# A change to a kernel

A Trainium2 kernel in raw Bass. Each change is traced through the code before it is run; then its result is given, and at the end why.

## The inputs

From the reference program:

~~~python
D_MODEL = 1024
BATCH = 1
SEQ = 512
DEPTH = 2
PLE_DIM = 256
ROPE_THETA = 500000.0
MAX_POS_OFFSET = 4096
A_HEAD_DIM = 64
A_HEADS = D_MODEL // (2 * A_HEAD_DIM)
A_ROT = A_HEAD_DIM // 4
A_PATTERNS = ((128, 1), (512, 4), (2048, 16))
B_HEADS = D_MODEL // 128
B_Q_LORA = 3 * D_MODEL // 8
B_KV_LORA = D_MODEL // 4
B_NOPE = 64
B_ROPE = 32
B_V = 64
C_HEAD_DIM = 64
C_HEADS = D_MODEL // (2 * C_HEAD_DIM)
C_ROT = C_HEAD_DIM // 4
D_FF = 256 * math.ceil(8 * D_MODEL / 3 / 256)
CONV_WIDTH = 3
Q_BLOCK = 128
LN_EPS = 1e-5
RMS_EPS = 1e-6
NEG_INF = -1e30
N_AB = (DEPTH + 1) // 2
N_C = DEPTH // 2
ALPHA = (2 * DEPTH) ** 0.25
BETA = (8 * DEPTH) ** -0.25
A_WIDTH = A_HEADS * A_HEAD_DIM
AB_IN = 3 * A_WIDTH + B_Q_LORA + B_KV_LORA + B_ROPE
AB_MIX = A_WIDTH + B_HEADS * B_V
C_QK = C_HEADS * 2 * C_HEAD_DIM
C_MIX = C_HEADS * 2 * C_HEAD_DIM
N_BRANCH = 4
BRANCH_WIDTH = D_MODEL // N_BRANCH
HEAD_DIM = 64
NSA_HEADS = BRANCH_WIDTH // HEAD_DIM
NSA_CMP_LEN = 32
def setup_inputs(seed=0):
    out = dict(first_inputs(seed))
    for name, value in second_inputs(seed + 1).items():
        if name != "x":
            out[name + "_2"] = value
    return out
def setup_inputs(seed=0):
    import zlib
    import numpy as np
    out = dict(_drawn_inputs(seed))
    spreads = {}
    factors = {'ab_q_norm': 8.0,
     'ab_kv_norm': 8.0,
     'c_subln': 8.0,
     'ffn_conv_b': 7.645,
     'cmp_pos_2': 5.358,
     'cmp_b1_2': 21.996,
     'cmp_b2_2': 8.0}
    for name, (base, spread) in spreads.items():
        noise = np.random.default_rng([zlib.crc32(name.encode()), seed]).standard_normal(out[name].shape)
        drawn = base * np.exp(spread * noise) if base else spread * noise
        out[name] = __import__('jax').numpy.asarray(drawn.astype(out[name].dtype))
    for name, factor in factors.items():
        out[name] = (out[name] * factor).astype(out[name].dtype)
    return out
~~~

## The kernel

This version passes the check below. Parts that the changes do not touch are left out, as marked.

~~~python
import math
from contextlib import ExitStack
import numpy as np
import concourse.bass as bass
from concourse import mybir
F32 = mybir.dt.float32
F32R = mybir.dt.float32r
BF16 = mybir.dt.bfloat16
I32 = mybir.dt.int32
ALU = mybir.AluOpType
ACT = mybir.ActivationFunctionType
AX_X = mybir.AxisListType.X
P = 128
S = 512
D = 1024
KD = D // P
ST = S // P
DEPTH = 2
HD = 64
# ... lines 20 to 51 left out
    for layer in range(DEPTH):
# ... lines 53 to 60 left out
    for layer in range(DEPTH):
# ... lines 62 to 205 left out
        for lo in range(0, P, width):
# ... lines 207 to 232 left out
    for lo in range(0, P, B_ROPE):
# ... lines 234 to 245 left out
    for lo in (0, HD):
# ... lines 247 to 290 left out
    for layer in range(DEPTH):
# ... lines 292 to 304 left out
    for layer in range(DEPTH):
# ... lines 306 to 320 left out
def build(nc, dram, out):
    ctx = ExitStack()
    with ctx:
        def sb(name, shape, dt=F32):
            return ctx.enter_context(nc.sbuf_tensor(name, shape, dt))
        def sem(name):
            return ctx.enter_context(nc.semaphore(name))
# ... lines 328 to 370 left out
        def parts(name, kb, *shape, base=region_at):
            size = 4 * int(np.prod(shape))
            return [nc.alloc_sbuf_tensor_at(f"{name}_{part}", [P, *shape], F32R, offset=base + int(1024 * kb) + i * size)
                    for i, part in enumerate(("hi", "lo"))]
        def parts_at(name, kbs, *shape):
            return [nc.alloc_sbuf_tensor_at(f"{name}_{part}", [P, *shape], F32R, offset=region_at + 1024 * kb)
                    for kb, part in zip(kbs, ("hi", "lo"))]
# ... lines 378 to 388 left out
        moving = parts("moving", 0, KD, S)
# ... lines 390 to 405 left out
        log_count = place(108, ST, S)
        cos_a, sin_a = rope_a[:, 0, :], rope_a[:, 1, :]
        cos_b, sin_b = place(116, S), place(118, S)
        qk_c = place(64, 16, S)
        v_c = place(96, ST, KD * P)
        square = place(64, KD, S)
        hid_kb = 2 * KF
        hid = parts("hid", 32, KF, S)
        conv_t = place(32 + 2 * hid_kb, 2, S)
        gelu_t = place(36 + 2 * hid_kb, 2, S)
        z_ffn = place(16, KD, S)
        square_sum, late_sum, drift, drift_sq = (place(120 + 2 * j, S) for j in range(4))
        square_late = place(0, 4, S)
        gained = parts("gained", 80, KD, S)
        p_in_t = place(40 + 2 * hid_kb, 2, S)
        p_parts = parts("p", 0, 2, S, base=prob_at)
        rope_parts = parts("rope", 4, 2, S, base=prob_at)
        sig_p = place(96, KD, S)
        kcvc = prob[:, 0, :]
        blocks_x = prob[:, 1:3, :].rearrange("p t (l n) -> p (t l) n", n=CMP_N)
        blocks = nc.alloc_sbuf_tensor_at("blocks", [P, CMP_LEN, 2, 2, CMP_N], F32R, offset=region_at + 32 * 1024)
        hid_sum = place(116.5, 2, 2 * CMP_N)
        pool_u, pool_a, pool_b = (place(32 + i * 2 * (PAD + S) / KB, 2, PAD + S) for i in range(3))
        nq = place(64, 2, S)
        ksw = place(68, 2, S)
        fqk = place(72, 4, S)
        v_s = place(80, ST, HD)
        v_w = place(81, ST, HD)
        v_f = place(82, ST, 4 * HD)
        decay_k, decay_q0 = parts("decay", 92, S)
        decay_q1 = nc.alloc_sbuf_tensor_at("decay_q1", [P, S], F32R, offset=region_at + 1024 * 96)
        cmp_p = place(98, S)
        cmp_pt = place(100, S)
        gate_sig = place(121, S)
        vc_bd = place(110, 2, P)
        hid_k = place(111, CMP_N)
        hid_v = place(111.125, 4, CMP_N)
        kc = place(111.625, CMP_N)
        gate_col = place(111.75, ST, 12)
        conv_u = place(112, 2, 2 + S)
        v_t = place(117, S)
        conv_x, conv_b = prob[:, 0:2, :], rstd
        sg = place(64, KD, S)
        sg_raw = [place(kb, S) for kb in (86, 88, 90, 102, 104, 106, 117, 119)]
        branch = parts("branch", 80, KD, S)
        sig_m = place(32, 2, N_BRANCH, S)
        acc = parts_at("acc", (48, 64), KD, S)
        full = [sem(f"slot{i}_full") for i in range(RING)]
        split_hi, split_ready = sem("split_hi"), sem("split_ready")
        hi_ready, parts_ready = sem("hi_ready"), sem("parts_ready")
        x_in = [sem(f"x_in{i}") for i in range(KD // 2)]
        hid_hi, hid_parts = sem("hid_hi"), sem("hid_parts")
        later_in, late_in, unit_set = sem("later_in"), sem("late_in"), sem("unit_set")
        half_done, block_done = sem("half_done"), sem("block_done")
        inputs_in = sem("inputs_in")
        setup_dve, setup_act = sem("setup_dve"), sem("setup_act")
        link_dve, link_act = sem("link_dve"), sem("link_act")
        v_stored = sem("v_stored")
        rope_raw, rope_split, rope_perm, roped = sem("rope_raw"), sem("rope_split"), sem("rope_perm"), sem("roped")
        rope_freed, rope_sined = sem("rope_freed"), sem("rope_sined")
        lat_raw, qb_stored, kb_stored = sem("lat_raw"), sem("qb_stored"), sem("kb_stored")
        squared, summed, std_ready, normed = sem("squared"), sem("summed"), sem("std_ready"), sem("normed")
        scored, maxed, exped, scaled = sem("scored"), sem("maxed"), sem("exped"), sem("scaled")
        turned, pt_stored, weighed, attended = sem("turned"), sem("pt_stored"), sem("weighed"), sem("attended")
        z_ready, mean_ready, centered = sem("z_ready"), sem("mean_ready"), sem("centered")
# ... lines 471 to 476 stand in the diff
        conv_mid2 = sem("conv_mid2")
        p_loaded, ple_sig, ple_term, x_ple = sem("p_loaded"), sem("ple_sig"), sem("ple_term"), sem("x_ple")
        kpe_spread = sem("kpe_spread")
        inverted, p0_scaled = sem("inverted"), sem("p0_scaled")
        c_inverse, c_spread = sem("c_inverse"), sem("c_spread")
        constants_bf = sem("constants_bf")
        stored, prepared, spread = sem("stored"), sem("prepared"), sem("spread")
        compress_step, cleared, gated = sem("compress_step"), sem("cleared"), sem("gated")
        sig_ready, merged, merge_link, x_next = sem("sig_ready"), sem("merged"), sem("merge_link"), sem("x_next")
        out_stored = sem("out_stored")
        T = {}
        T["v"] = Tally([("A", i) for i in range(4)] + [("B", i) for i in range(4)] + [("C", i) for i in range(8)])
        T["squared"], T["summed"], T["std"], T["normed"] = Tally(), Tally(), Tally(), Tally()
        for n in range(5):
            T["squared"].add(("lat", n))
        for j in range(2):
            T["summed"].add(("lat", j)), T["std"].add(("lat", j))
        for n in range(5):
            T["normed"].add(("lat", n))
        def plan_ln(i):
            for n in range(KD):
                T["squared"].add(("ln", i, n)), T["normed"].add(("ln", i, n))
            T["summed"].add(("ln", i)), T["std"].add(("ln", i))
            for n in range(1, KD if i % 2 else KD - 1):
                T["square_added"].add((i, n))
            for n in range(direct(i)):
                T["shifted"].add((i, n))
            for n in range(direct(i), KD):
                T["prescaled"].add((i, n))
        def direct(i):
            return 4 if i % 2 else 5
        T["square_added"], T["shifted"], T["prescaled"] = Tally(), Tally(), Tally()
        plan_ln(0), plan_ln(1)
        for n in range(C_HEADS):
            T["squared"].add(("C", n)), T["normed"].add(("C", n))
        for g in range(2):
            T["summed"].add(("C", g)), T["std"].add(("C", g))
        plan_ln(2), plan_ln(3)
        for i in range(DEPTH + 1):
            for n in range(KD):
                T["squared"].add(("rms", i, n)), T["normed"].add(("rms", i, n))
            T["summed"].add(("rms", i)), T["std"].add(("rms", i))
        T["parts"] = Tally([("x", 0, n) for n in range(KD)] + [("lat", n) for n in range(5)])
        for layer in range(DEPTH):
            keys = [("mix", layer, n) for n in range(KD)] + [("ln", 2 * layer, n) for n in range(KD)]
            keys += [("p", layer)] + [("ln", 2 * layer + 1, n) for n in range(KD)]
            keys += [("x", 1, n) for n in range(KD if layer == 0 else 0)]
            for key in keys:
                T["parts"].add(key)
        for layer in range(DEPTH):
            for key in [*[("gained", layer, n) for n in range(KD)], *[("h2", layer, n) for n in range(KD)], ("blocks", layer)]:
                T["parts"].add(key)
            for t in GATE_ORDER:
                T["parts"].add(("branch", layer, t))
        T["stored"], T["prepared"] = Tally(), Tally()
        for layer in range(DEPTH):
            for key in ["gsig", "fl", "ln", "gcol", "vs", "vw", "fq0", "fq1", "fk0", "fk1", "hidk", "hidv", "pool0", "pool1", "cmp_exp", "fv0", "fv1",
                        "fv2", "fv3", "cx0", "cx1", "cb0", "cb1",
                        "pm0", "pm1", "pm2", "pm3", *[f"sr{t}" for t in range(8)], *[f"sg{t}" for t in GATE_ORDER]]:
                T["stored"].add((key, layer))
            for key in ["kcvc", "small", "kskw", "vsvw", "blocks", "hid", "vc", "decay", "cmp_shift", "cmp_p", "cmp_pt", "pooled",
                        "cu0", "cu1", "convy0", "convy1"]:
                T["prepared"].add((key, layer))
        first_c = TURN_AT[("C", 0), 0]
        def blend_slot(t, c):
# ... lines 542 to 549 left out
        def both(parts, at):
            return parts[0][at], parts[1][at]
# ... lines 552 to 573 left out
        def _(pe):
# ... lines 575 to 585 left out
            def project(key, bank, rhs, ready=None, halfway=None):
                w = arrived(key)
                for k in range(KD):
# ... lines 589 to 593 left out
                    if ready:
                        pe.wait_ge(parts_ready, T["parts"][ready + (k,)])
# ... lines 596 to 599 left out
            def project_pair(first, two_banks, ready):
# ... lines 601 to 603 left out
                for k in range(KD):
# ... lines 605 to 607 left out
                    pe.wait_ge(parts_ready, T["parts"][ready + (k,)])
# ... lines 609 to 638 left out
            def tokens_values(keys, lhs, banks, width, per, ready=None):
                for i, key in enumerate(keys):
                    w = arrived(key)
                    if ready:
                        pe.wait_ge(parts_ready, T["parts"][ready + (i * per + per - 1,)])
# ... lines 644 to 750 left out
            def residual_norm(i):
# ... lines 752 to 763 left out
                if i % 2 == 0:
                    pe.wait_ge(squared, T["squared"][("ln", i, KD - 1)])
# ... lines 766 to 780 left out
            def feed_forward(i):
# ... lines 782 to 784 left out
                project_pair(n0, (psum[0][:], psum[2][:]), ("ln", i - 1))
# ... lines 786 to 837 left out
            def per_layer(layer):
                for n in range(KD):
                    if n == 0:
                        pe.wait_ge(parts_ready, T["parts"][("p", layer)])
# ... lines 842 to 844 left out
                        project_pair(AT[("plegate", layer, 0)], (psum[0][:], psum[1][:]), ("ln", 2 * layer + 1))
# ... lines 846 to 883 left out
            def mixer_b():
                pe.wait_ge(parts_ready, T["parts"][("lat", 4)])
# ... lines 886 to 973 left out
            def compress(layer, i):
                if i == 0:
                    pe.wait_ge(parts_ready, T["parts"][("blocks", layer)])
# ... lines 977 to 1107 left out
            def merge(layer):
                n0 = AT[("merge", layer, 0, 0)]
                per = N_BRANCH + 1
                with pe.Fori(0, KD // 4) as it:
                    for d in range(4):
# ... lines 1113 to 1126 left out
                        pe.wait_ge(parts_ready, T["parts"][("branch", layer, GATE_ORDER[-1])])
# ... lines 1128 to 1172 left out
        def _(act):
            linked = [0]
            def link(ins):
                linked[0] += 1
                ins.then_inc(link_act, 1)
                act.wait_ge(link_act, linked[0])
            def raw(job, dst, src, scale=1.0, bias=None):
                if bias is None:
                    ins = act.activation(dst, src, ACT.Copy, scale=scale)
                else:
                    ins = act.activation(dst, src, ACT.Identity, bias=bias, scale=scale)
                ins.then_inc(rope_raw, 1)
# ... lines 1185 to 1250 left out
                        finish(units[n // ST - 2])
                act.activation(table_in[:, 1:2], col("eps_ln"), ACT.Sqrt)
                for at in turns[-3:]:
                    copy_turned(*at)
                for u in units[-2:]:
                    finish(u)
            def load_p(layer):
                act.dma_start(p_in_t, dram["p_t"][:, layer * 2 * S:layer * 2 * S + 2 * S].rearrange(
                    "p (t s) -> p t s", t=2)).then_inc(p_loaded, 16)
            def setup():
                for i in range(KD // 2):
                    act.dma_start(x[:, 2 * i:2 * i + 2, :], dram["x_t"][:, 2 * i * S:2 * i * S + 2 * S].rearrange(
                        "p (t s) -> p t s", t=2)).then_inc(x_in[i], 16)
                for n in range(KD):
                    act.wait_ge(x_in[n // 2], 16)
                    upper(("x", 0, n), moving[0][:, n, :], x[:, n, :])
                lo = TABS["log_count"]
                act.dma_start(log_count, dram["tables"][:, lo:lo + ST * S].rearrange("p (q k) -> p q k", q=ST)).then_inc(
                    later_in, 16)
                act.dma_start(small_w[:, :], dram["small_w"]).then_inc(later_in, 16)
                act.dma_start(cmp_pos[:, :], dram["cmp_pos"]).then_inc(later_in, 16)
                act.dma_start(b2v[:, :], dram["b2v"]).then_inc(later_in, 16)
                load_p(0)
                act.nop().then_inc(sig_ready, N_BRANCH)
                act.wait_ge(setup_dve, SETUP["rest"])
                act.activation(sin_a, rest[:, 0, :], ACT.Sin)
                act.activation(sin_b, rest[:, 1, :], ACT.Sin)
                act.activation(angle[:, :, :], rest[:, :, :], ACT.Sin, scale=0.5).then_inc(setup_act, 1)
                act.wait_ge(setup_dve, SETUP["lam_sums"])
                act.activation(neg_lam[:, 2:4], neg_lam[:, 0:2], ACT.Exp).then_inc(setup_act, 1)
            def mixer_a():
                values(range(4), ("vA", 3), lambda i: v_ab[:, i, :], lambda i: psum[i])
                act.wait_ge(constants_bf, 3)
                for n in range(5):
                    act.wait_ge(block_done, done(("lat", n)))
                    act.activation(lat[:, n, :], psum[n % 4][:], ACT.Copy).then_inc(lat_raw, 1)
                    act.wait_ge(lat_raw, n + 1)
                    act.activation(lat_square[:, n, :], lat[:, n, :], ACT.Square).then_inc(squared, 1)
                act.wait_ge(block_done, done(("kpe", 0)))
                raw_upper(("kpe",), psum[1][0:B_QK, :])
                for t in range(8):
                    act.wait_ge(block_done, done(("qkA", t)))
                    raw_upper(("qkA", t), psum[t % 4][:], HD ** -0.5 if t < 4 else 1.0)
                    if t == 0:
                        deviation(("lat", 0), psum[6], Q_LORA, col("eps_rms"), 0)
                        deviation(("lat", 1), psum[7], KV_LORA, col("eps_rms"), 1)
            def mixer_b():
                act.wait_ge(block_done, done(("qup", 0)))
                for r in range(2):
                    raw_upper(("qB", r), psum[r][:], B_QK ** -0.5)
                for h in range(B_HEADS):
                    act.wait_ge(block_done, done(("qup", 1 + h // 4)))
                    bank = psum[2 + h // 2 if h < 4 else 4 + h // 2]
                    act.activation(q_b[0:B_NOPE, h, :], bank[HD * (h % 2):HD * (h % 2) + HD, :], ACT.Copy,
                                   scale=B_QK ** -0.5).then_inc(qb_stored, 1)
                act.wait_ge(block_done, done(("kvk", 0)))
                for h in range(B_HEADS):
                    act.activation(k_b[0:B_NOPE, h, :], psum[h // 2][HD * (h % 2):HD * (h % 2) + HD, :],
                                   ACT.Copy).then_inc(kb_stored, 1)
                values(range(4), ("kvv", 0), lambda i: v_ab[:, i, :], lambda i: psum[4 + i])
            def split_mix(layer, last, tiles):
                act.wait_ge(block_done, done(last))
                for n in tiles:
                    act.wait_ge(normed, T["normed"][("C", n)])
                    upper(("mix", layer, n), moving[0][:, n, :], mix[:, n, :])
# ... lines 1316 to 1321 stand in the diff
                src = z_ffn if i % 2 else z
                scaled_ahead(i)
                through_bank = range(1, 4 if i % 2 else KD - 1)
                for n in range(KD):
                    if n < direct(i):
                        act.wait_ge(shifted, T["shifted"][(i, n)])
                    else:
                        act.wait_ge(z_ready, KD * i + n + 1)
                    if n == 0:
                        dst = square_sum
                    elif n in through_bank:
                        if n >= 3:
                            act.wait_ge(square_added, T["square_added"][(i, n - 2)])
                        dst = psum[4 + n % 2][:]
                    else:
                        dst = square_late[:, n - 4, :]
                    act.activation(dst, src[:, n, :], ACT.Square).then_inc(squared, 1)
                act.wait_ge(mean_ready, i + 1)
                act.activation(drift, psum[5][:], ACT.Copy, scale=1.0 / D).then_inc(drift_ready, 1)
                act.wait_ge(drift_ready, i + 1)
                act.activation(drift_sq, drift, ACT.Square).then_inc(drift_squared, 1)
                act.wait_ge(variance, i + 1)
                act.activation(std[:, 0, :], std[:, 1, :], ACT.Sqrt, bias=col("eps_ln")).then_inc(std_ready, 1)
                name = ("ln_mix_b", "ln_ffn_b")[i % 2]
                for n in range(KD):
                    act.wait_ge(normed, T["normed"][("ln", i, n)])
                    act.activation(moving[0][:, n, :], scaled_bank(i, n), ACT.Identity,
                                   bias=col(name, KD * (i // 2) + n)).then_inc(hi_ready, 1)
            def feed_forward(i):
                layer = i // 2
                n0 = AT[("gate", layer, 0)]
                act.wait_ge(p_loaded, 16 * (layer + 1))
                upper(("p", layer), p_parts[0][:, :, :], p_in_t)
                with act.Fori(0, KF // 2) as it:
                    for par in range(2):
                        w1 = COLS["conv_w"] + layer * 3 * KF + KF + par
                        b = COLS["conv_b"] + layer * KF + par
                        act.wait_ge(block_done, 4 * it + (n0 + 2 * par + 1))
                        act.activation(conv_t[:, par, :], psum[par][:], ACT.Identity,
                                       scale=cols[:, bass.ds(2 * it + w1, 1)],
                                       bias=cols[:, bass.ds(2 * it + b, 1)]).then_inc(conv_mid, 1)
                        act.wait_ge(conv_done, 2 * it + (par + 1 + KF * layer))
                        act.activation(gelu_t[:, par, :], conv_t[:, par, :], ACT.Gelu_apprx_tanh).then_inc(gelu_done, 1)
                        act.wait_ge(hid_ready, 2 * it + (par + 3 + KF * layer))
                        act.activation(hid[0][:, 2 * it + par, :], gelu_t[:, par, :], ACT.Copy).then_inc(hid_hi, 1)
            def per_layer(layer):
                for n in range(KD):
                    act.wait_ge(block_done, done(("plegate", layer, n)))
                    act.activation(sig_p[:, n, :], psum[n % 4][:], ACT.Sigmoid).then_inc(ple_sig, 1)
                    if layer and n:
                        gain(0, n - 1)
                if layer:
                    gain(0, KD - 1)
                if layer == 0:
                    act.wait_ge(parts_ready, T["parts"][("p", 0)])
                    load_p(1)
                    for n in range(KD):
                        act.wait_ge(x_ple, n + 1)
                        upper(("x", 1, n), moving[0][:, n, :], x[:, n, :])
                else:
                    act.wait_ge(parts_ready, T["parts"][("p", 1)])
                    act.dma_start(late, dram["tables"][:, TABS["cos2"]:NTABS]).then_inc(late_in, 16)
            def heads_ab(kind):
                if kind == "A":
                    act.activation(table_in[:, 0:1], col("eps_ln"), ACT.Exp)
# ... lines 1387 to 1419 left out
            def project_second(layer):
# ... lines 1421 to 1432 left out
                for c in range(2):
                    rows = slice(HD * c, HD * c + HD)
                    ins = act.activation(blocks[rows, :, 0, c, :], blocks_x[rows], ACT.Copy)
                ins.then_inc(hi_ready, 1)
# ... lines 1437 to 1510 left out
        def _(dve):
            linked = [0]
            def link(ins):
                linked[0] += 1
                ins.then_inc(link_dve, 1)
                dve.wait_ge(link_dve, linked[0])
            def rope_first(job, bank, tile, cos, scale=1.0):
                g, rows = ROPE_AT[job], tile.shape[0]
                hi, lo = (part[0:rows, g % 2, :] for part in rope_parts)
                dve.wait_ge(rope_raw, g + 1)
                dve.scalar_tensor_tensor(out=lo, in0=bank, scalar=scale, in1=hi.bitcast(F32), op0=ALU.mult,
# ... lines 1522 to 1524 left out
            def rope_second(job, tile, sin, outs=None):
# ... lines 1526 to 1531 left out
                for out, at in outs or [(tile, slice(0, rows))]:
                    ins = dve.tensor_tensor(out, bank[at], tile[at], ALU.add)
                ins.then_inc(roped, 1)
            def rope(job, tile, rows, cos, sin, n=S, outs=None):
# ... lines 1536 to 1540 left out
                for out, at in outs or [(tile, slice(0, rows))]:
                    ins = dve.tensor_tensor(out, tile[at], tmp[at], ALU.add)
                ins.then_inc(roped, 1)
            def lower(key, pair, src):
                dve.wait_ge(hi_ready, T["parts"][key])
                dve.tensor_tensor(pair[1], src, pair[0].bitcast(F32), ALU.subtract).then_inc(parts_ready, 1)
# ... lines 1547 to 1551 left out
            def normalize(key, tiles, gains, buf, behind=None, first=None, bank=None):
# ... lines 1553 to 1557 left out
                for n, (dst, src) in enumerate(tiles):
                    if bank is not None and n >= 3:
                        dve.wait_ge(parts_ready, T["parts"][("h2", key[1], n - 3)])
# ... lines 1561 to 1609 left out
            def setup():
# ... lines 1611 to 1616 left out
                def step(ins):
                    n[0] += 1
                    ins.then_inc(setup_dve, 1)
# ... lines 1620 to 1668 left out
            def latent_norms():
                steps = []
                for j, (name, lo, hi) in enumerate((("q_norm", 0, 3), ("kv_norm", 3, 5))):
# ... lines 1672 to 1675 left out
                    for n in range(lo, hi):
# ... lines 1677 to 1679 left out
                        steps.append(scale)
                return steps
            def split_here(key, n, src):
                dve.tensor_copy(moving[0][:, n, :], src).then_inc(hi_ready, 1)
                lower(key, both(moving, np.s_[:, n, :]), src)
            def mixed_steps():
                def split(n):
                    dve.wait_ge(block_done, done(("kvv", 0)))
                    dve.wait_ge(attended, GROUP_AT[("A" if n < 4 else "B", n % 4)] + 1)
                    split_here(("mix", 0, n), n, mix[:, n, :])
                return [(0 if n < 4 else ST * (n - 3) + 4, lambda n=n: split(n)) for n in range(KD)]
            def latent_steps():
                steps = [lambda: rope_second(("qkA", 7), qk_a[:, 7, :], sin_a)]
                for n in range(5):
                    def split(n=n):
                        if n == 0:
                            dve.wait_ge(block_done, done(("qkA", 7)))
                            dve.wait_ge(normed, T["normed"][("lat", 4)])
                        split_here(("lat", n), n, lat[:, n, :])
                    steps.append(split)
                for j in range(B_HEADS // 2):
                    def spread(j=j):
                        dve.wait_ge(roped, ROPE_AT[("kpe",)] + 1)
                        dve.tensor_copy(k_b[B_NOPE:B_QK, 2 * j:2 * j + 2, :], kpe[B_NOPE:B_QK, :].unsqueeze(1).broadcast_to(
                            [B_ROPE, 2, S])).then_inc(kpe_spread, 1)
                    steps.append(spread)
                return steps
            def split_mix(layer, tiles):
                for n in tiles:
                    lower(("mix", layer, n), both(moving, np.s_[:, n, :]), mix[:, n, :])
            def heads_ab(kind):
                if kind == "A":
                    dve.wait_ge(later_in, 16 * N_LATER)
                attention([u for u in UNITS if u[0] == kind], lambda u: mix[:, (0 if u[0] == "A" else 4) + u[1], :],
                          masked=kind == "A", first=latent_steps() if kind == "A" else mixed_steps())
            def add_early(tiles, n, early, summed_all):
                ins = dve.tensor_tensor(early_sum, tiles[:, 0, :] if n == 1 else early_sum, tiles[:, n, :], ALU.add)
                if n == early - 1:
                    ins.then_inc(summed_all, 1)
                else:
                    link(ins)
            def shift(i, n):
                tiles = z_ffn if i % 2 else z
                return dve.scalar_tensor_tensor(out=tiles[:, n, :], in0=psum[6][:], scalar=-1.0 / (EARLY * P),
                                                in1=tiles[:, n, :], op0=ALU.mult, op1=ALU.add)
            def add_squares(i, n):
                dve.wait_ge(squared, T["squared"][("ln", i, n)])
                if n > 1:
                    dve.wait_ge(square_added, T["square_added"][(i, n - 1)])
                src = square_late[:, n - 4, :] if i % 2 and n >= 4 else psum[4 + n % 2][:]
                dve.tensor_tensor(square_sum, src, square_sum, ALU.add).then_inc(square_added, 1)
            def residual(i):
                layer = i // 2
                tiles = z_ffn if i % 2 else z
                def bank_of(n):
                    if i % 2 == 0:
                        dve.wait_ge(block_done, done(("mixout", layer, n)))
                        return psum[n % 4][:]
                    if n < 4:
                        dve.wait_ge(block_done, done(("down", layer, 0, KF // 2 - 1)))
                        return psum[4 + n][:]
                    if n < KD - 1:
                        dve.wait_ge(down_out, 6 * layer + n)
                    else:
                        dve.wait_ge(block_done, done(("down", layer, 1, KF // 2 - 1)))
                    return psum[n - 4][:]
                def add_product(n):
                    dve.tensor_tensor(tiles[:, n, :], bank_of(n), tiles[:, n, :], ALU.add).then_inc(z_ready, 1)
                for n in range(direct(i)):
                    dve.scalar_tensor_tensor(out=tiles[:, n, :], in0=x[:, n, :], scalar=ALPHA, in1=bank_of(n),
                                             op0=ALU.mult, op1=ALU.add).then_inc(z_ready, 1)
                    if 0 < n < EARLY:
                        dve.wait_ge(z_ready, KD * i + n + 1)
                        add_early(tiles, n, EARLY, z_summed)
                dve.wait_ge(shift_ready, i + 1)
                dve.wait_ge(z_ready, KD * i + direct(i))
                for n in range(direct(i)):
                    shift(i, n).then_inc(shifted, 1)
                for n in range(direct(i), KD):
                    dve.wait_ge(prescaled, T["prescaled"][(i, n)])
                    ins = shift(i, n)
                link(ins)
                if i % 2:
                    for n in range(1, 4):
                        add_squares(i, n)
                    for n in range(4, KD):
                        add_product(n)
                    for n in range(4, KD):
                        add_squares(i, n)
                    return
                add_squares(i, 1)
                add_squares(i, 2)
                add_product(5)
                add_squares(i, 3)
                dve.wait_ge(z_ready, KD * i + 6)
                link(dve.tensor_tensor(late_sum, z[:, 4, :], z[:, 5, :], ALU.add))
                add_squares(i, 4)
                add_squares(i, 5)
                add_product(6)
                dve.wait_ge(z_ready, KD * i + 7)
                dve.tensor_tensor(late_sum, late_sum, z[:, 6, :], ALU.add).then_inc(late_summed, 1)
                add_squares(i, 6)
                add_product(7)
            def norm(i):
                t = z_ffn if i % 2 else z
                gain, bias = (("ln_mix_g", "ln_mix_b"), ("ln_ffn_g", "ln_ffn_b"))[i % 2]
                def centre(n):
                    dve.scalar_tensor_tensor(out=t[:, n, :], in0=psum[5][:], scalar=-1.0 / D, in1=t[:, n, :],
                                             op0=ALU.mult, op1=ALU.add).then_inc(centered, 1)
                def lower_biased(n):
                    hi, lo = both(moving, np.s_[:, n, :])
                    dve.wait_ge(hi_ready, T["parts"][("ln", i, n)])
                    dve.scalar_tensor_tensor(out=lo, in0=scaled_bank(i, n), scalar=col(bias, KD * (i // 2) + n),
                                             in1=hi.bitcast(F32), op0=ALU.add, op1=ALU.subtract).then_inc(parts_ready, 1)
                dve.wait_ge(drift_ready, i + 1)
                dve.wait_ge(z_ready, KD * i + KD)
                early = 1 if i % 2 else 2
                for n in range(early):
                    centre(n)
                dve.wait_ge(drift_squared, i + 1)
                dve.wait_ge(summed, T["summed"][("ln", i)])
                dve.scalar_tensor_tensor(out=std[:, 1, :], in0=psum[7][:], scalar=1.0 / D, in1=drift_sq, op0=ALU.mult,
                                         op1=ALU.subtract).then_inc(variance, 1)
                for n in range(early, CENTRED):
                    centre(n)
                dve.wait_ge(std_ready, T["std"][("ln", i)])
                inverse(rstd[:, 0, :], std[:, 0, :], slice(0, P))
                dve.wait_ge(centered, CENTRED * (i + 1))
                for n in range(KD):
                    if n >= 2:
                        lower_biased(n - 2)
                        dve.wait_ge(parts_ready, T["parts"][("ln", i, n - 2)])
                    if n >= CENTRED:
                        dve.wait_ge(recentered, (KD - CENTRED) * i + n - CENTRED + 1)
                    dve.scalar_tensor_tensor(out=scaled_bank(i, n), in0=t[:, n, :], scalar=col(gain, KD * (i // 2) + n),
# ... lines 1815 to 1824 stand in the diff
                w = COLS["conv_w"] + layer * 3 * KF
                lower(("p", layer), both(p_parts, np.s_[:, :, :]), p_in_t)
                with dve.Fori(0, KF // 2) as it:
                    for par in range(2):
                        f1 = par + 1 + KF * layer
                        c, a = conv_t[:, par, :], psum[par]
                        dve.wait_ge(conv_mid, 2 * it + f1)
                        dve.scalar_tensor_tensor(out=c[:, 1:S], in0=a[:, 0:S - 1],
                                                 scalar=cols[:, bass.ds(2 * it + (w + par), 1)], in1=c[:, 1:S],
                                                 op0=ALU.mult, op1=ALU.add).then_inc(conv_mid2, 1)
                        dve.wait_ge(conv_mid2, 2 * it + f1)
                        dve.scalar_tensor_tensor(out=c[:, 0:S - 1], in0=a[:, 1:S],
                                                 scalar=cols[:, bass.ds(2 * it + (w + 2 * KF + par), 1)], in1=c[:, 0:S - 1],
                                                 op0=ALU.mult, op1=ALU.add).then_inc(conv_done, 1)
                        dve.wait_ge(gelu_done, 2 * it + f1)
                        dve.wait_ge(block_done, 4 * it + (n0 + 2 * par + 2))
                        dve.tensor_tensor(gelu_t[:, par, :], gelu_t[:, par, :], psum[2 + par][:],
                                          ALU.mult).then_inc(hid_ready, 1)
                        dve.wait_ge(hid_hi, 2 * it + f1)
# ... lines 1844 to 1849 stand in the diff
                    dve.wait_ge(block_done, done(("pleproj", layer, n // 4)))
                    dve.tensor_tensor(psum[4 + n % 4][:], sig_p[:, n, :], psum[4 + n % 4][:], ALU.mult).then_inc(ple_term, 1)
                    dve.wait_ge(ple_term, KD * layer + n + 1)
                    dve.tensor_tensor(x[:, n, :], x[:, n, :], psum[4 + n % 4][:], ALU.add).then_inc(x_ple, 1)
                    if layer and n:
                        lower_gained(0, n - 1)
                        if n < KD - 1:
                            add_square(0, n - 1)
                if layer:
                    last_gained(0)
                for n in range(KD if layer == 0 else 0):
                    lower(("x", 1, n), both(moving, np.s_[:, n, :]), x[:, n, :])
            def mixer_c():
                for t in range(16):
                    if t:
                        rope_second(("qkC", t - 1), qk_c[:, t - 1, :], sin_a)
                    rope_first(("qkC", t), psum[t % 4][:], qk_c[:, t, :], cos_a, HD ** -0.5 if t < 8 else 1.0)
            def heads_c():
                turns = [(u, i) for u in UNITS if u[0] == "C" for i in range(ST)]
                def invert(n):
                    t = TURN_AT[turns[n]]
                    at = 2 * (t % 4)
                    dve.wait_ge(exped, 2 * t + 2)
                    link(dve.reciprocal(rownorm[:, at:at + 2], rowsum[:, at:at + 2]))
                    dve.tensor_tensor(rownorm[:, at:at + 2], rownorm[:, at:at + 2], neg_lam[:, 4:6], ALU.mult).then_inc(inverted, 1)
                def blend(n):
                    t = TURN_AT[turns[n]]
                    at = 2 * (t % 4)
                    dve.wait_ge(inverted, n + 1)
                    dve.wait_ge(p0_scaled, n + 1)
                    dve.scalar_tensor_tensor(out=blend_slot(t, 0), in0=blend_slot(t, 1), scalar=rownorm[:, at + 1:at + 2],
                                             in1=blend_slot(t, 0), op0=ALU.mult, op1=ALU.add).then_inc(scaled, 2)
                for n, turn in enumerate(turns):
                    t = TURN_AT[turn]
                    dve.wait_ge(scored, t + 1)
                    dve.tensor_reduce(negmax[:, 2 * (t % 4):2 * (t % 4) + 2], banks[:, 2 * (t % 2):2 * (t % 2) + 2, :], AX_X, ALU.max,
                                      negate=True).then_inc(maxed, 2)
                    if n == 0:
                        rope_second(("qkC", 15), qk_c[:, 15, :], sin_a)
                    if n >= 2:
                        blend(n - 2)
                    if n >= 1:
                        invert(n - 1)
                last = len(turns) - 1
                blend(last - 1)
                invert(last)
                blend(last)
                for g in range(2):
                    dve.wait_ge(std_ready, T["std"][("C", g)])
                    link(dve.transpose(rstd[:, g, :], std[:, g, :]))
                    link(dve.reciprocal(inverse_tmp[:, :], rstd[:, g, :].rearrange("p (b r) -> p b r", r=32)[:, :, 0]))
                    ins = dve.transpose(rstd[:, g, :], inverse_tmp[:, :].unsqueeze(2).broadcast_to([P, S // 32, 32]))
                    ins.then_inc(c_inverse, 1)
                    dve.wait_ge(c_inverse, g + 1)
                for n in range(C_HEADS):
                    dve.wait_ge(c_spread, n + 1)
                    dve.scalar_tensor_tensor(out=mix[:, n, :], in0=mix[:, n, :], scalar=neg_lam[:, 6:7],
                                             in1=psum[4 + n % 4][:], op0=ALU.mult, op1=ALU.mult).then_inc(normed, 1)
                    if n:
                        split_mix(1, (n - 1,))
                split_mix(1, (C_HEADS - 1,))
            def lower_gained(i, n):
                hi, lo = both(gained, np.s_[:, n, :])
                dve.wait_ge(hi_ready, T["parts"][("gained", i, n)])
                if i == 0:
                    dve.wait_ge(x_ple, KD * DEPTH - KD + n + 1)
                dve.scalar_tensor_tensor(out=lo, in0=x[:, n, :], scalar=col("norm2_g", KD * i + n), in1=hi.bitcast(F32),
                                         op0=ALU.mult, op1=ALU.subtract).then_inc(parts_ready, 1)
# ... lines 1918 to 1945 left out
            def project_second(layer):
# ... lines 1947 to 1951 left out
                dve.wait_ge(parts_ready, T["parts"][("h2", layer, KD - 1)])
# ... lines 1953 to 1958 left out
                for j in range(2):
                    ins = dve.tensor_tensor(
                        blocks_x[:, 16 * j:16 * j + 16, 0:CMP_N - 1], by_16[:, :, j:j + CMP_N - 1],
                        pos[:, 16 * j:16 * j + 16].unsqueeze(2).broadcast_to([P, 16, CMP_N - 1]), ALU.add)
                ins.then_inc(prepared, 1)
                dve.wait_ge(hi_ready, T["parts"][("blocks", layer)])
                for c in range(2):
                    rows = slice(HD * c, HD * c + HD)
                    ins = dve.tensor_tensor(blocks[rows, :, 1, c, :], blocks_x[rows], blocks[rows, :, 0, c, :].bitcast(F32),
                                            ALU.subtract)
                ins.then_inc(parts_ready, 1)
# ... lines 1970 to 1979 left out
                for h in range(4):
                    rows = slice(32 * h, 32 * h + 32)
                    ins = dve.tensor_tensor(vc_bd[rows, h // 2, HD * (h % 2):HD * (h % 2) + HD], psum[3][rows, 0:HD],
                                            b2v[rows, layer * HD:layer * HD + HD], ALU.add)
                ins.then_inc(prepared, 1)
                rope(("kc", layer), kc, P, tab("cos2c", CMP_N), tab("sin2c", CMP_N), CMP_N)
                stored_at("ln")
# ... lines 1987 to 1989 left out
                hi, lo = decay_q1[:, :], mix[:, 6, :]
                link(dve.tensor_copy(hi, mix[:, 7, :]))
                link(dve.tensor_tensor(lo, mix[:, 7, :], hi.bitcast(F32), ALU.subtract))
                for name, rows in (("fox_k", decay_k[:, :]), ("fox_q0", decay_q0[:, :]), ("fox_q1", decay_q1[:, :])):
                    link(dve.tensor_scalar(rows, hi.bitcast(F32), col(name, 0), col(name, 2), ALU.mult, ALU.add))
                    ins = dve.scalar_tensor_tensor(out=rows, in0=lo, scalar=col(name, 1), in1=rows.bitcast(F32), op0=ALU.mult,
                                                   op1=ALU.add)
                ins.then_inc(prepared, 1)
                dve.wait_ge(compress_step, 4 * layer + 3)
                for odd in range(2):
# ... lines 2000 to 2002 left out
                    ins = dve.tensor_tensor(
                        std[:, 1, :].rearrange("p (a b n) -> p a b n", b=2, n=CMP_N)[:, :, odd, :], s8,
                        best.unsqueeze(2).broadcast_to([P, 8, CMP_N]), ALU.add)
                ins.then_inc(prepared, 1)
# ... lines 2007 to 2067 left out
            def merge(layer):
# ... lines 2069 to 2076 left out
                with dve.Fori(0, KD // 4) as it:
                    for d in range(4):
# ... lines 2079 to 2081 left out
                        for i in range(N_BRANCH):
                            ins = dve.tensor_tensor(t[:, i, :], t[:, i, :], psum[4 + i][:], ALU.mult)
                        ins.then_inc(merge_link, 1)
                        dve.wait_ge(merge_link, 16 * it + (4 * d + 1 + 32 * layer))
                        ins = dve.tensor_tensor(t[:, 0:2, :], t[:, 0:2, :], t[:, 2:4, :], ALU.add)
                        ins.then_inc(merge_link, 1)
                        dve.wait_ge(merge_link, 16 * it + (4 * d + 2 + 32 * layer))
                        ins = dve.tensor_tensor(t[:, 0, :], t[:, 0, :], t[:, 1, :], ALU.add)
                        ins.then_inc(merge_link, 1)
                        dve.wait_ge(merge_link, 16 * it + (4 * d + 3 + 32 * layer))
                        hi, lo = both(acc, np.s_[:, 4 * it + d, :])
                        dve.tensor_copy(hi, t[:, 0, :]).then_inc(merge_link, 1)
                        dve.wait_ge(merge_link, 16 * it + (4 * d + 4 + 32 * layer))
                        dve.tensor_tensor(lo, t[:, 0, :], hi.bitcast(F32), ALU.subtract).then_inc(merged, 1)
# ... lines 2096 to 2117 left out
        def _(pool):
# ... lines 2119 to 2131 left out
            def split_blocks(lo, hi):
                with pool.Fori(lo // RING, hi // RING) as it:
# ... lines 2134 to 2148 left out
            def split_up_to(lo, hi):
                even = min(-(-lo // RING) * RING, hi)
                for n in range(lo, even):
                    split(n % RING, n, (16 * (n // RING) + 16, n - RING + 1))
                whole = max(hi // RING * RING, even)
                if whole > even:
                    split_blocks(even, whole)
                for n in range(whole, hi):
# ... lines 2157 to 2178 left out
~~~

## The check

Each version is built for the chip and then run in the instruction-level simulator with its race detector on. The run must end, and the outputs must be finite and agree with the reference within bounds. A version can fail by a data race, a semaphore race, a deadlock, NaN or inf, wrong values, a read of memory that it has not written, or a refusal by the build. The simulator fills memory that was never written with NaN and refuses most reads of bytes that still belong to an earlier tile.

## Change 1, to the kernel above

~~~diff
--- before.py
+++ after.py
@@ -471,6 +471,7 @@
         z_summed, squares_summed = sem("z_summed"), sem("squares_summed")
         shift_ready, shifted, prescaled, down_out = sem("shift_ready"), sem("shifted"), sem("prescaled"), sem("down_out")
         square_added, late_summed, variance = sem("square_added"), sem("late_summed"), sem("variance")
+        x_joined = sem("x_joined")
         drift_squared, drift_ready, recentered = sem("drift_squared"), sem("drift_ready"), sem("recentered")
         conv_mid, conv_done, gelu_done, hid_ready = (sem("conv_mid"), sem("conv_done"), sem("gelu_done"),
                                                      sem("hid_ready"))
@@ -1316,6 +1317,8 @@
             def scaled_ahead(i):
                 tiles = z_ffn if i % 2 else z
                 act.wait_ge(block_done, done(("down", i // 2, 0, 0) if i % 2 else ("mixout", i // 2, 0)))
+                if i % 2:
+                    act.wait_ge(x_joined, i // 2 + 1)
                 for n in range(direct(i), KD):
                     act.activation(tiles[:, n, :], x[:, n, :], ACT.Copy, scale=ALPHA).then_inc(prescaled, 1)
             def norm_squares(i):
@@ -1815,10 +1818,14 @@
                                              in1=rstd[:, 0, :], op0=ALU.mult, op1=ALU.mult).then_inc(normed, 1)
                 lower_biased(KD - 2)
                 lower_biased(KD - 1)
-                dve.wait_ge(parts_ready, T["parts"][("ln", i, KD - 1)])
+                if i % 2:
+                    dve.wait_ge(parts_ready, T["parts"][("ln", i, KD - 1)])
+                    join_parts()
+            def join_parts():
                 for n in range(KD):
                     hi, lo = both(moving, np.s_[:, n, :])
-                    dve.tensor_tensor(x[:, n, :], hi.bitcast(F32), lo.bitcast(F32), ALU.add)
+                    ins = dve.tensor_tensor(x[:, n, :], hi.bitcast(F32), lo.bitcast(F32), ALU.add)
+                return ins
             def feed_forward(i):
                 layer = i // 2
                 n0 = AT[("gate", layer, 0)]
@@ -1844,6 +1851,7 @@
                         tile = 2 * it + par
                         dve.tensor_tensor(hid[1][:, tile, :], gelu_t[:, par, :], hid[0][:, tile, :].bitcast(F32),
                                           ALU.subtract).then_inc(hid_parts, 1)
+                join_parts().then_inc(x_joined, 1)
             def per_layer(layer):
                 for n in range(KD):
                     dve.wait_ge(ple_sig, KD * layer + n + 1)
~~~

### Trace

1. Hunks in order.
   - Semaphore `x_joined` is added.
   - ACT `scaled_ahead(i)` waits `x_joined >= i // 2 + 1` for odd i.
   - DVE `norm(i)` keeps its final `parts_ready` wait and the join only for odd i. The join becomes `join_parts`, which reads both `moving` parts and writes x[:, 0..7].
   - DVE `feed_forward` ends with `join_parts().then_inc(x_joined, 1)`.

2. Counts. `feed_forward` should run once per layer, giving x_joined 1 then 2. ACT waits for 1 at i=1 and 2 at i=3. Only DVE increments and nothing clears it. The numbers match, so no semaphore race shows.

3. Can the new wait deadlock? The join needs only the end of the DVE loop. That loop needs `conv_mid`, `gelu_done`, `hid_hi` and `block_done` of the gate/up blocks. ACT supplies its share inside its own `feed_forward` loop, and `scaled_ahead(1)` belongs to the norm squares after it. PE needs `hid_parts`, which is incremented before the join. No cycle appears in the printed lines.

4. Do the `moving` parts survive until the late join? `moving` covers region 0 to 32 KiB: hi at 0-16, lo at 16-32. KF is 2816/128 = 22, so `hid` covers 32 to 120 KiB, `conv_t` 120-124, `gelu_t` 124-128 and `p_in_t` from 128. `p_parts` sits at `prob_at`. None of these reaches `moving`.

5. `z_ffn = place(16, KD, S)` lies exactly on the lo part. ACT writes z_ffn[:, 4..7] in `scaled_ahead`, and the new wait puts those writes after all eight join reads. `square_late = place(0, 4, S)` lies on hi tiles 0-3. ACT writes it later on the same queue, behind the same wait. Both aliases are closed by `act.wait_ge(x_joined, i // 2 + 1)`.

6. Is lo complete when the late join reads it? The removed `parts_ready` wait guarded that. In the FFN, gate/up goes through `pe.wait_ge(parts_ready, T["parts"][ready + (k,)])` up to k=7, then `block_done`, ACT's `conv_mid` and DVE's `conv_mid` wait. That chain orders the lower parts before the join. No printed reader needs x between the even norm and the join.

7. Now the DVE neighbours after the join. In `residual(1)` the first instruction is `scalar_tensor_tensor(out=tiles[:, 0, :], in0=x[:, 0, :], scalar=ALPHA, in1=bank_of(0))`. Its only printed wait is `block_done >= done(("down", 0, 0, 21))`. Does that wait cover the join's write of x[:, 0, :]? The down product consumes `hid`, released by `hid_hi` and `hid_parts`; the last `hid_parts` increment precedes the join. PE has no printed wait on `x_joined`. The wait can therefore be met without the join having completed.

8. DVE itself never waits on `x_joined`. The Trainium skill's Vector page says the DRAIN does not make a same-engine read-after-write safe without a semaphore. It also reports that one intervening DVE op removed the stale read in its measurement. For x[:, 0] seven join instructions intervene, so silicon values would probably be right. That measurement does not supply a semaphore edge for a race detector.

9. How does the code treat separated pairs? In the even residual, `add_product(5)` is followed by `add_squares(i, 3)`, and still `dve.wait_ge(z_ready, KD * i + 6)` precedes the read of z[:, 5]. `blend` waits on `inverted` although a reduce lies between. This supports, without proving, that distance alone is not accepted as ordering.

10. Later trips: at n=1 the product reads x[:, 1] before `wait_ge(z_ready, KD * i + n + 1)` in that trip, so x[:, 1] also lacks an edge. After that wait (value 10 at i=1) the earlier join completions are covered, so n=2 and n=3 are ordered. Step 7's exposure is thus two tiles, and it repeats at i=3.

11. Was it covered before? The old join stood before the FFN loop, whose waits on DVE's own `conv_mid2` came after it, so x was observed complete. For odd norms, `per_layer` waits `ple_term` before reading x[:, 0], which still covers that join. The even case alone lost its edge.

12. Weighing: the count, the aliases and the lower-part reads close. The unordered read of x[:, 0, :] in the odd residual is present on every schedule, unless omitted lines between the two calls contain a later DVE wait or the detector credits queue order. The forecast is a data race on x between `join_parts` and `residual(1)`.

Verdict before the run: it fails with a data race (chance of passing: 30 in 100).

### Result

The version failed with a data race.

~~~text
RaceCondition: Single-core race (core 0)
READ(x) without proper synchronization with prior op WRITE(x) which is DVE instruction #449, but this READ is only synchronized with DVE instructions through #448.
Prior Instruction I-12648 : DVE TensorTensor out=[dt.float32@x_set:[[4096, 128], [1, 512]]] in=[dt.float32@moving_hi_49_set:[[4096, 128], [1, 512]], dt.float32@moving_lo_50_set:[[4096, 128], [1, 512]]] op=AluOpType.add 
Current Instruction I-12657 : DVE TensorScalarPtr wait:S[block_done]>=86 out=[dt.float32@region_set+4096:[[34304, 128], [1, 512]]] in=[dt.float32@x_set:[[4096, 128], [1, 512]], 1.4142135623730951, dt.float32@bank_set+2048:[[4096, 128], [1, 512]]] op0=AluOpType.mult reverse0=False op1=AluOpType.add reverse1=False apply_transpose=False is_tensor_scalar_addr=False is_scalar_tensor_tensor=True is_tensor_tensor_scan=False negate_second_output=False  update:S[z_ready]++1
~~~

## Trying a fix

Steps 7 and 10 found this: I-12648 is the join's write of x[:, 0, :] (DVE #449), I-12657 the odd residual's read, whose `block_done` >= 86 covers DVE only through #448. DVE must wait on `x_joined` after the join; there, one wait covers x[:, 1, :] and both layers.

~~~diff
--- before.py
+++ after.py
@@ -1853,4 +1853,5 @@
                                           ALU.subtract).then_inc(hid_parts, 1)
                 join_parts().then_inc(x_joined, 1)
+                dve.wait_ge(x_joined, layer + 1)
             def per_layer(layer):
                 for n in range(KD):
~~~

The increment sits on the last of eight joins in one queue, so the wait orders every x write, and every read of `moving`, before `residual` reads x and overwrites z_ffn. DVE waits for 1, then 2, both from its own earlier instructions: no cycle, and the second increment follows the first wait. ACT's wait is unchanged. The remaining risk is a fault in left-out lines that relied on the even norm's join; a pass is likely. Chance of passing: 88 in 100.

The patched version passed the check.

The run confirms that one DVE wait at the end of `feed_forward` closes the reported read, and no second fault showed; the patched version was not run on a chip. The patch cures the order. It makes DVE's next instructions wait for the last join; ACT's late scaling and the moved join stay. An increment per join, with a wait per tile in `residual`, would be finer but changes the count that ACT waits for.

## Why change 1 failed

The deciding rule, borne out by the message, is that for a read after a write the race detector does not count DVE queue order as completion. The Vector engine page of the Trainium skill likewise says that the DRAIN alone does not make a same-engine read-after-write safe.

In the kernel before the change, the even join stood before the loop, and `dve.wait_ge(conv_mid2, ...)` on a later DVE instruction covered it.

On a chip, seven joins separate this write from its read, and the page measured that one intervening DVE op removed the stale read. Likely only the checker objects. Not run on a chip.

The trace in hindsight. The forecast was right, by the real cause: step 7 decided it by asking which wait covers the join, and step 8 by refusing queue order. One step has a false number: step 7's `done(("down", 0, 0, 21))`; the code says `KF // 2 - 1`, which is 10 for KF = 22. The argument stands with 10. Step 5's last sentence is too wide: the ACT wait holds only ACT's writes, while DVE itself writes z_ffn[:, 0..3] over the lo part in `residual`, behind the joins in its own queue; the message does not report that write. The result settles the doubt in steps 8 and 9 whether distance counts as ordering: it does not for this checker. It also settles step 12's doubt about a hidden DVE wait. Step 10's second exposed tile, x[:, 1], was not reported; it rests on the unprinted `EARLY` only for where exposure ends. The patched version lacks it, since its wait follows the joins at the end of `feed_forward`, ahead of the whole residual.

To carry over. When a write is moved later on one engine, check that between it and the same engine's next reader stands a wait that is met only after that write has completed, or an explicit drain, and find which old waits between the two used to do this unnamed.
